# A change to a kernel

A Trainium2 kernel in Tile for eight cores. Each change is traced through the code before it is run; then its result is given, and at the end why.

## The inputs

From the reference program:

~~~python
D_MODEL = 1024
BATCH = 1
SEQ = 512
DEPTH = 1
D_RNN = D_MODEL // 2
N_RNN_BLOCKS = 8
RNN_BLOCK = D_RNN // N_RNN_BLOCKS
CONV_WIDTH = 4
CONV_LEFT = 2
LRU_C = 8.0
N_ATTN_HEADS = 8
HEAD_DIM = 64
D_ATTN = N_ATTN_HEADS * HEAD_DIM
DILATED_PATTERNS = ((128, 1), (512, 4), (2048, 16))
Q_BLOCK = 128
N_BUCKETS = 32
MAX_DISTANCE = 1024
D_MIX = D_RNN + D_ATTN
D_IN = 2 * D_RNN + 3 * D_ATTN
D_FF = 4 * D_MODEL
EPS = 1e-6
NEG_INF = -1e30
kernel_name = "hybrid_rglru_dilated_attn_block"
_drawn_inputs = setup_float32
def setup_float32(seed: int = 0) -> dict:
    key = jax.random.key(0)
    ks = jax.random.split(key, 24)
    f32 = jnp.float32
    def nrm(k, shape, s):
        return jax.random.normal(k, shape, f32) * s
    def gain(k, shape):
        return 1.0 + 0.02 * jax.random.normal(k, shape, f32)
    def lam(k):
        u = jax.random.uniform(k, (DEPTH, D_RNN), f32, minval=0.9, maxval=0.999)
        s = u ** (1.0 / LRU_C)
        return jnp.log(s) - jnp.log1p(-s)
    return {
        "x": jax.random.normal(ks[0], (BATCH, SEQ, D_MODEL), f32),
        "attn_norm_g": gain(ks[1], (DEPTH, D_MODEL)),
        "w_in": nrm(ks[2], (DEPTH, D_MODEL, D_IN), D_MODEL ** -0.5),
        "conv_w": nrm(ks[3], (DEPTH, CONV_WIDTH, D_RNN), CONV_WIDTH ** -0.5),
        "conv_b": nrm(ks[4], (DEPTH, D_RNN), 0.01),
        "lru_wa_fwd": nrm(ks[5], (DEPTH, N_RNN_BLOCKS, RNN_BLOCK, RNN_BLOCK), RNN_BLOCK ** -0.5),
        "lru_ba_fwd": nrm(ks[6], (DEPTH, D_RNN), 0.01),
        "lru_wx_fwd": nrm(ks[7], (DEPTH, N_RNN_BLOCKS, RNN_BLOCK, RNN_BLOCK), RNN_BLOCK ** -0.5),
        "lru_bx_fwd": nrm(ks[8], (DEPTH, D_RNN), 0.01),
        "lru_lam_fwd": lam(ks[9]),
        "lru_wa_bwd": nrm(ks[10], (DEPTH, N_RNN_BLOCKS, RNN_BLOCK, RNN_BLOCK), RNN_BLOCK ** -0.5),
        "lru_ba_bwd": nrm(ks[11], (DEPTH, D_RNN), 0.01),
        "lru_wx_bwd": nrm(ks[12], (DEPTH, N_RNN_BLOCKS, RNN_BLOCK, RNN_BLOCK), RNN_BLOCK ** -0.5),
        "lru_bx_bwd": nrm(ks[13], (DEPTH, D_RNN), 0.01),
        "lru_lam_bwd": lam(ks[14]),
        "rel_bias": nrm(ks[15], (N_BUCKETS, N_ATTN_HEADS), 0.5),
        "norm_rnn_g": gain(ks[16], (DEPTH, D_RNN)),
        "norm_attn_g": gain(ks[17], (DEPTH, D_ATTN)),
        "w_out": nrm(ks[18], (DEPTH, D_MIX, D_MODEL), D_MIX ** -0.5),
        "mlp_norm_g": gain(ks[19], (DEPTH, D_MODEL)),
        "w_up": nrm(ks[20], (DEPTH, D_MODEL, D_FF), D_MODEL ** -0.5),
        "w_down": nrm(ks[21], (DEPTH, D_FF, D_MODEL), D_FF ** -0.5),
        "final_norm_g": gain(ks[22], (D_MODEL,)),
    }
def setup_float32(seed=0):
    import zlib
    import numpy as np
    out = dict(_drawn_inputs(seed))
    spreads = {}
    factors = {'lru_ba_fwd': 41.056,
     'lru_bx_fwd': 31.713,
     'lru_ba_bwd': 41.651,
     'lru_bx_bwd': 30.773,
     'norm_rnn_g': 74.933,
     'norm_attn_g': 79.315,
     'mlp_norm_g': 14.172,
     'final_norm_g': 22.615}
    for name, (base, spread) in spreads.items():
        noise = np.random.default_rng([zlib.crc32(name.encode()), seed]).standard_normal(out[name].shape)
        drawn = base * np.exp(spread * noise) if base else spread * noise
        out[name] = __import__('jax').numpy.asarray(drawn.astype(out[name].dtype))
    for name, factor in factors.items():
        out[name] = (out[name] * factor).astype(out[name].dtype)
    return out
def setup_inputs():
    return {k: jnp.asarray(v).astype(jnp.bfloat16) for k, v in setup_float32(0).items()}
~~~

## The kernel

This version passes the check below.

~~~python
import math
from contextlib import ExitStack
import ml_dtypes
import numpy as np
from concourse import bass, mybir
from concourse.masks import make_identity
from concourse.libnrt import (
    CoreAddress,
    get_dma_mask_from_physical,
    logical_to_physical_core_id,
)
BF = mybir.dt.bfloat16
F32 = mybir.dt.float32
A = mybir.AluOpType
AF = mybir.ActivationFunctionType
GROUPS = [list(range(8))]
SEQ = 512
EPS = 1e-6
def input_shard_spec():
    eight = ("core_a", "core_b", "hbm")
    return {
        "conv_w": (None, None, eight),
        "conv_b": (None, eight),
        "lru_wa_fwd": (None, eight, None, None),
        "lru_wx_fwd": (None, eight, None, None),
        "lru_wa_bwd": (None, eight, None, None),
        "lru_wx_bwd": (None, eight, None, None),
        "lru_ba_fwd": (None, eight),
        "lru_bx_fwd": (None, eight),
        "lru_lam_fwd": (None, eight),
        "lru_ba_bwd": (None, eight),
        "lru_bx_bwd": (None, eight),
        "lru_lam_bwd": (None, eight),
        "rel_bias": (None, eight),
        "w_up": (None, None, "core_a"),
        "w_down": (None, "core_a", None),
    }
def bucket_table():
    d = np.arange(1024, dtype=np.int64) - 511
    n = np.abs(d)
    nf = np.maximum(n, 1).astype(np.float32)
    large = 8 + (
        np.log(nf / np.float32(8)) / np.float32(math.log(1024 / 8)) * np.float32(8)
    ).astype(np.int32)
    large = np.minimum(large, 15)
    bucket = np.where(d > 0, 16, 0) + np.where(n < 8, n, large)
    table = np.zeros((35, 1024), np.float32)
    table[bucket, np.arange(1024)] = 1.0
    count = (
        (n <= 64).astype(np.int32)
        + ((n <= 256) & (d % 4 == 0)).astype(np.int32)
        + ((n <= 1024) & (d % 16 == 0)).astype(np.int32)
    )
    rest = np.where(count > 0, np.log(np.maximum(count, 1)), -1e30).astype(np.float32)
    for i in range(32, 35):
        table[i] = rest.astype(ml_dtypes.bfloat16).astype(np.float32)
        rest = np.where(count > 0, rest - table[i], 0.0).astype(np.float32)
    return (-table).astype(ml_dtypes.bfloat16)
def kernel(tc, ins, outs):
    nc = tc.nc
    E = mybir.EngineType
    with (
        tc.sbuf_pool(name="sb", bufs=1) as sb,
        tc.sbuf_pool(name="rot", bufs=2) as rot,
        tc.psum_pool(name="ps", bufs=1) as ps,
        tc.manual_schedule(engines={E.PE, E.Activation, E.DVE, E.SP}),
    ):
        body(tc, nc, ins, outs, sb, rot, ps)
def body(tc, nc, ins, outs, sb, rot, ps):
    out = outs[0]
    V, S, G, T = nc.vector, nc.scalar, nc.gpsimd, nc.tensor
    def bank(tag, shape, dtype=F32, bufs=1):
        return ps.tile(shape, dtype, tag=tag, name=tag, bufs=bufs)
    def bt(shape, dtype=F32):
        return bank("bt", shape, dtype, 2)
    def bg(shape, dtype=F32):
        return bank("bg", shape, dtype, 2)
    sync = mybir.DependencyInfo(mybir.DependencyClass.Sync, mybir.DependencyReason.DATA)
    def after(d, first):
        tc.add_manual_dep(d.ins, first.ins.name, sync, reason="order of the DMA queue")
    ident = sb.tile([128, 128], BF, name="ident")
    make_identity(nc, ident[:])
    x = sb.tile([128, 4, 1024], BF, name="x")
    xin = ins["x"][0].rearrange("(a p) d -> p a d", p=128)
    for e, a, n in ((nc.sync, 0, 1), (S, 1, 1), (S, 2, 2)):
        e.dma_start(out=x[:, a : a + n, :], in_=xin[:, a : a + n, :])
    pr = sb.tile([16, 128], BF, name="pr")
    prg = sb.tile([8, 128], BF, name="prg")
    S.dma_start(out=pr[1:5, 0:64], in_=ins["conv_w"][0])
    S.preload_act_table_set("natural_log_exp_and_others")
    relb = sb.tile([35, 1], BF, name="relb")
    V.memset(relb[32:35, :], 1.0)
    nc.sync.dma_start(out=relb[0:32, :], in_=ins["rel_bias"][:, :])
    table_d = nc.inline_tensor(bucket_table(), name="table_d")
    table = sb.tile([35, 1024], BF, name="table")
    nc.sync.dma_start(out=table[:], in_=table_d[:])
    nc.sync.dma_start(out=prg[:], in_=ins["attn_norm_g"][0].rearrange("(a b) -> a b", a=8))
    pid = nc.sync.partition_id()
    win = sb.tile([128, 8, 5, 64], BF, name="win")
    w_in = ins["w_in"][0].rearrange("(k p) (b d) -> p b k d", p=128, b=5)
    for b in range(5):
        nc.sync.dma_start(out=win[:, :, b, :], in_=w_in[:, b, :, bass.ds(pid * 64, 64)])
    G.dma_start(out=pr[0:1, 0:64], in_=ins["conv_b"][:, :])
    for h, d in enumerate(("fwd", "bwd")):
        c = slice(64 * h, 64 * h + 64)
        G.dma_start(out=pr[5:6, c], in_=ins["lru_lam_" + d][:, :])
        G.dma_start(out=pr[6:7, c], in_=ins["lru_ba_" + d][:, :])
        G.dma_start(out=pr[7:8, c], in_=ins["lru_bx_" + d][:, :])
    G.dma_start(out=pr[8:16, :], in_=ins["mlp_norm_g"][0].rearrange("(a b) -> a b", a=8))
    gw = sb.tile([128, 2, 4], BF, name="gw")
    gwf = sb.tile([128, 2, 4], F32, name="gwf")
    for h, d in enumerate(("rnn", "attn")):
        G.dma_start(out=gw[:, h], in_=ins["norm_%s_g" % d][0].rearrange("(p q) -> p q", q=4))
    onesb = sb.tile([128, 128], BF, name="onesb")
    warm = sb.tile([128, 512], BF, name="warm")
    V.memset(warm[:], 0.0)
    V.memset(onesb[:], 1.0)
    wg = sb.tile([128, 2, 128], BF, name="wg")
    V.memset(wg[:], 0.0)
    eps = sb.tile([128, 1], F32, name="eps")
    V.memset(eps[:], EPS)
    lnhalf = sb.tile([128, 1], F32, name="lnhalf")
    V.memset(lnhalf[:], math.log(0.5))
    ones2 = sb.tile([128, 1], BF, name="ones2")
    V.memset(ones2[:], 1.0 / 512)
    diag = sb.tile([128, 5, 128], BF, name="diag")
    V.memset(diag[:], 0.0)
    xr = sb.tile([128, SEQ + 4], BF, name="xr")
    V.memset(xr[:, 0:2], 0.0)
    V.memset(xr[:, SEQ + 2 : SEQ + 4], 0.0)
    got = sb.tile([128, 1024], BF, name="got")
    G.memset(got[:], 0.0)
    tail = sb.tile([128, 4, 162], BF, name="tail")
    G.memset(tail[:], 0.0)
    identf = sb.tile([128, 128], F32, name="identf")
    V.tensor_copy(identf[:], ident[:])
    vec = sb.tile([1, 1024], F32, name="vec")
    hank = sb.tile([128, 896], F32, name="hank")
    wo = sb.tile([128, 2, 4, 1024], BF, name="wo")
    w_out = ins["w_out"][0].rearrange("(h p q) d -> h p q d", h=2, q=4)
    wup = sb.tile([128, 8, 2048], BF, name="wup")
    w_up = ins["w_up"][0].rearrange("(k p) f -> p k f", p=128)
    wdn = sb.tile([128, 16, 1024], BF, name="wdn")
    w_down = ins["w_down"][0].rearrange("(k p) f -> p k f", p=128)
    xg = sb.tile([128, 1024], BF, name="xg")
    def spread_row(name, src):
        t = sb.tile([128, 1024], BF, name=name)
        return t, nc.sync.dma_start(
            out=t[:], in_=src.rearrange("(a b) -> a b", a=1).to_broadcast([128, 1024])
        )
    def load_up(f):
        return nc.sync.dma_start(
            out=wup[:, :, 512 * f : 512 * f + 512], in_=w_up[:, :, 512 * f : 512 * f + 512]
        )
    def heat(n, tag, cols=512):
        w = bank(tag, [128, 512], F32, 2 if tag in ("bt", "bg") else 1)
        for _ in range(n):
            T.matmul(w[:, 0:cols], warm[:, 0:128], warm[:, 0:cols], start=True, stop=True)
    def heat_on(tile):
        w = bank("b3", [128, 512])
        T.matmul(w[:, 0:128], tile[:, 0:128], tile[:, 0:128], start=True, stop=True)
    heat(5, "bg")
    xt = sb.tile([128, 8, SEQ], BF, name="xt", tag="xt")
    gd = sb.tile([128, 128], BF, name="gd")
    ss = sb.tile([128, 4], F32, name="ss")
    prs = bank("b4", [128, SEQ])
    def turn(a):
        tp = bt([128, 8, 128], BF)
        for k in range(8):
            T.transpose(tp[:, k], x[:, a, 128 * k : 128 * k + 128], ident[:])
        t = slice(128 * a, 128 * a + 128)
        (S.copy if a % 2 else V.tensor_copy)(xt[:, :, t], tp[:])
    def gram(a):
        t = slice(128 * a, 128 * a + 128)
        g = bg([128, 128])
        for k in range(8):
            T.matmul(g[:], xt[:, k, t], xt[:, k, t], start=k == 0, stop=k == 7)
        V.tensor_tensor_reduce(
            gd[:], g[:], identf[:], 1.0, 0.0, op0=A.mult, op1=A.add, accum_out=ss[:, a : a + 1]
        )
    def gain(e, b):
        e.tensor_tensor(
            win[:, :, b, :], win[:, :, b, :], gin[:].unsqueeze(2).to_broadcast([128, 8, 64]), op=A.mult
        )
    for h, d in enumerate(("fwd", "bwd")):
        s = slice(64 * h, 64 * h + 64)
        nc.sync.dma_start(out=wg[s, 0, s], in_=ins["lru_wa_" + d][0, 0])
        nc.sync.dma_start(out=wg[s, 1, s], in_=ins["lru_wx_" + d][0, 0])
    nc.sync.dma_start(out=xg[:], in_=ins["x"][0][bass.ds((pid % 4) * 128, 128), :])
    nc.sync.dma_start(out=wo[:, 0], in_=w_out[0])
    turn(0)
    turn(1)
    gram(0)
    V.tensor_copy(pr[0:5, 64:128], pr[0:5, 0:64])
    turn(2)
    turn(3)
    prt = bank("b1", [128, 8], BF)
    T.transpose(prt[:], prg[:], ident[0:8, 0:8])
    gin = sb.tile([128, 8], BF, name="gin")
    V.tensor_copy(gin[:], prt[:])
    gain(V, 0)
    gain(G, 1)
    for a in range(1, 4):
        gram(a)
    prt2 = bt([128, 16], BF)
    T.transpose(prt2[:], pr[:], ident[0:16, 0:16])
    pt = sb.tile([128, 16], F32, name="pt")
    V.tensor_copy(pt[:], prt2[:])
    sp = sb.tile([128, 6], F32, name="sp")
    sp4 = sb.tile([128, 2], F32, name="sp4")
    V.tensor_scalar(sp[:, 0:1], pt[:, 5:6], -1.0, None, op0=A.mult)
    V.tensor_tensor(sp[:, 1:2], sp[:, 0:1], pt[:, 5:6], op=A.min)
    rv = sb.tile([128, 4], F32, name="rv")
    rvh = sb.tile([128, 4], BF, name="rvh")
    rvl = sb.tile([128, 4], BF, name="rvl")
    S.activation(ss[:], ss[:], AF.Ln, bias=eps[:], scale=1.0 / 1024)
    S.activation(rvh[:], ss[:], AF.Exp, scale=-0.5)
    S.activation(rv[:], ss[:], AF.Exp, scale=-0.5)
    S.activation(sp[:, 2:3], sp[:, 1:2], AF.Exp)
    S.activation(sp[:, 3:4], sp[:, 2:3], AF.Ln, bias=1.0)
    S.preload_act_table_set("gelu_apprx_tanh_and_others")
    dr = sb.tile([128, 2, 4, 128], BF, name="dr")
    def tap(t):
        V.tensor_scalar(diag[0:64, t, :], ident[0:64, :], pt[0:64, 1 + t : 2 + t], None, op0=A.mult)
        V.tensor_scalar(
            diag[64:128, 4 - t, :], ident[64:128, :], pt[64:128, 1 + t : 2 + t], None, op0=A.mult
        )
    def spread(i, v):
        V.tensor_tensor(
            dr[:, i], ident[:].unsqueeze(1).to_broadcast([128, 4, 128]),
            v[:].unsqueeze(2).to_broadcast([128, 4, 128]), op=A.mult,
        )
    tap(0)
    spread(0, rvh)
    V.tensor_tensor(rvl[:], rv[:], rvh[:], op=A.subtract)
    tap(1)
    spread(1, rvl)
    pvs = []
    for i in range(2):
        pvs.append(bank("b%d" % (2 + i), [1, 512]))
        T.matmul(pvs[i][:], relb[:], table[:, 512 * i : 512 * i + 512], start=True, stop=True)
    pa = bank("b1", [128, SEQ])
    for k in range(8):
        T.matmul(
            pa[:], win[:, k, 0:2].rearrange("p a b -> p (a b)"), xt[:, k],
            start=k == 0, stop=k == 7,
        )
        if k == 6:
            for i in range(2):
                T.matmul(
                    prs[:], onesb[:], dr[:, i].rearrange("p a t -> p (a t)"), start=i == 0, stop=i == 1
                )
    tap(2)
    tap(3)
    V.tensor_scalar(sp[:, 4:5], sp[:, 0:1], 0.0, 4.0, op0=A.max, op1=A.mult)
    V.scalar_tensor_tensor(sp4[:, 0:1], sp[:, 3:4], 4.0, sp[:, 4:5], op0=A.mult, op1=A.add)
    hb = sb.tile([128, 2], F32, name="hb")
    V.tensor_scalar(hb[:], pt[:, 6:8], 0.5, None, op0=A.mult)
    V.tensor_scalar(sp4[:, 1:2], sp4[:, 0:1], -1.0, None, op0=A.mult)
    R = sb.tile([128, SEQ], F32, name="R")
    S.copy(R[:], prs[:])
    for i in range(2):
        S.copy(vec[:, 512 * i : 512 * i + 512], pvs[i][:])
    vap = vec[:]
    nc.sync.dma_start(
        out=hank[:],
        in_=bass.AP(tensor=vap.tensor, offset=vap.offset, ap=[vap.ap[0], [1, 128], [1, 896]]),
    )
    nc.sync.dma_start(out=wo[:, 1], in_=w_out[1])
    for f in range(3):
        load_up(f)
    for b in range(2, 5):
        gain(G, b)
    G.tensor_copy(gwf[:], gw[:])
    def gain_out(q):
        return G.tensor_tensor(
            wo[:, 0, q], wo[:, 0, q], gwf[:, 0, q : q + 1].to_broadcast([128, 1024]), op=A.mult
        )
    for q in range(2):
        gain_out(q)
    pb = bank("b2", [128, SEQ])
    pvv = bank("b3", [128, 4, 64])
    halves = (slice(0, 256), slice(256, 512))
    for t in (slice(0, 258), slice(258, 512)):
        o = slice(t.start + 2, t.stop + 2)
        V.tensor_tensor(xr[0:64, o], pa[0:64, t], R[0:64, t], op=A.mult)
        V.tensor_tensor(xr[64:128, o], pa[0:64, ::-1][:, t], R[0:64, ::-1][:, t], op=A.mult)
    gt = sb.tile([64, SEQ], BF, name="gt")
    V.tensor_tensor(gt[:], pa[64:128, :], R[64:128, :], op=A.mult)
    def qk(k):
        T.matmul(
            pb[:], win[:, k, 2:4].rearrange("p a b -> p (a b)"), xt[:, k], start=k == 0, stop=k == 7
        )
    for k in range(5):
        qk(k)
    pcs = [bt([128, 256]), bt([128, 256])]
    for i in range(2):
        for t in range(5):
            o = 256 * i + t
            T.matmul(pcs[i][:], diag[:, t], xr[:, o : o + 256], start=t == 0, stop=t == 4)
    xc = sb.tile([128, SEQ], BF, name="xc")
    S.activation(xc[:, halves[0]], pcs[0][:], AF.Identity, bias=pt[:, 0:1])
    gl = sb.tile([64, SEQ], BF, name="gl")
    S.activation(gl[:], gt[:], AF.Gelu_apprx_tanh)
    V.tensor_scalar(xc[:, halves[1]], pcs[1][:], pt[:, 0:1], None, op0=A.add)
    pgr = bg([128, SEQ])
    pgi = bg([128, SEQ])
    thr = sb.tile([128, SEQ], F32, name="thr")
    for i, h in enumerate(halves):
        T.matmul(pgr[:, h], wg[:, 0], xc[:, h], start=True, stop=True)
        S.activation(thr[:, h], pgr[:, h], AF.Tanh, bias=hb[:, 0:1], scale=0.5)
        if i == 0:
            qk(5)
            qk(6)
    T.matmul(pgi[:], wg[:, 1], xc[:], start=True, stop=True)
    qk(7)
    for a in range(4):
        for k in range(8):
            T.matmul(
                pvv[:, a], xt[:, k, 128 * a : 128 * a + 128], win[:, k, 4], start=k == 0, stop=k == 7
            )
    qt = sb.tile([64, SEQ], BF, name="qt")
    V.scalar_tensor_tensor(
        qt[:].rearrange("p (a t) -> p a t", a=4),
        pb[0:64].rearrange("p (a t) -> p a t", a=4)[:, :, ::-1],
        -0.125,
        R[0:64].rearrange("p (a t) -> p a t", a=4)[:, :, ::-1],
        op0=A.mult, op1=A.mult,
    )
    kt = sb.tile([64, SEQ], BF, name="kt")
    V.tensor_tensor(kt[:], pb[64:128, :], R[64:128, :], op=A.mult)
    vv = sb.tile([128, 4, 64], BF, name="vv")
    V.tensor_tensor(vv[:], pvv[:], rv[:].unsqueeze(2).to_broadcast([128, 4, 64]), op=A.mult)
    u = sb.tile([128, SEQ], F32, name="u")
    S.activation(u[:], thr[:], AF.Tanh, bias=sp4[:, 0:1], scale=sp4[:, 0:1])
    thi = sb.tile([128, SEQ], F32, name="thi")
    S.activation(thi[:], pgi[:], AF.Tanh, bias=hb[:, 1:2], scale=0.5)
    S.preload_act_table_set("natural_log_exp_and_others")
    gx = sb.tile([128, SEQ], BF, name="gx")
    G.tensor_tensor(thi[:], thi[:], xc[:], op=A.mult)
    last_gx = G.tensor_tensor(gx[:], thi[:], xc[:], op=A.add)
    aa = sb.tile([128, SEQ], F32, name="aa")
    S.activation(aa[:], thr[:], AF.Exp, bias=sp4[:, 1:2], scale=sp4[:, 1:2])
    a2 = sb.tile([128, SEQ], F32, name="a2")
    S.activation(a2[:], aa[:], AF.Square)
    for q in range(2, 4):
        after(gain_out(q), last_gx)
    ptt = sb.tile([128, 4, SEQ], BF, name="ptt", tag="ptt")
    yr = sb.tile([64, 2, 4, 128], BF, name="yr")
    ya = sb.tile([64, 2, 4, 128], BF, name="ya")
    sc, lgs, nms, p_s, tps, dens = {}, {}, {}, {}, {}, {}
    def score(a, tag):
        sc[a] = bank(tag, [128, SEQ], F32, 2 if tag == "bg" else 1)
        T.matmul(sc[a][:], qt[:, 128 * a : 128 * a + 128], kt[:], start=True, stop=True)
    def bias(a):
        lgs[a] = rot.tile([128, SEQ], F32, name="lg", bufs=4)
        nms[a] = rot.tile([128, 1], F32, name="nm", bufs=4)
        o = 384 - 128 * a
        V.tensor_tensor_reduce(
            lgs[a][:], sc[a][:], hank[:, o : o + SEQ], 1.0, 3e38, op0=A.add, op1=A.min,
            accum_out=nms[a][:],
        )
    def expo(a):
        p_s[a] = rot.tile([128, SEQ], BF, name="p", bufs=4)
        dens[a] = rot.tile([128, 1], F32, name="den", bufs=4)
        S.activation(p_s[a][:], lgs[a][:], AF.Exp, bias=nms[a][:], scale=-1.0, accum_out=dens[a][:])
    def norm(a):
        rd = rot.tile([128, 1], F32, name="rd")
        V.reciprocal(rd[:], dens[a][:])
        V.tensor_scalar(p_s[a][:], p_s[a][:], rd[:], None, op0=A.mult)
    def turn_p(a):
        tps[a] = bt([128, 4, 128], BF)
        for k in range(4):
            T.transpose(tps[a][:, k], p_s[a][:, 128 * k : 128 * k + 128], ident[:])
    def keep_p(a, e=V.tensor_copy):
        e(ptt[:, :, 128 * a : 128 * a + 128], tps[a][:, :, ::-1])
    py = {0: bank("b4", [64, 2, 128])}
    def pv(a, i):
        for k in range(4):
            T.matmul(
                py[i][:, a % 2], vv[:, k], ptt[:, k, 128 * a : 128 * a + 128],
                start=k == 0, stop=k == 3,
            )
    score(0, "b1")
    score(1, "b2")
    bias(0)
    expo(0)
    score(2, "bg")
    bias(1)
    expo(1)
    heat(1, "b3")
    bias(2)
    score(3, "b1")
    heat_on(gx)
    bias(3)
    V.scalar_tensor_tensor(a2[:], a2[:], 1.0, u[:], op0=A.add, op1=A.mult)
    S.activation(a2[:], a2[:], AF.Ln)
    cf = sb.tile([128, SEQ], BF, name="cf")
    S.activation(cf[:], a2[:], AF.Exp, bias=lnhalf[:], scale=0.5)
    expo(2)
    expo(3)
    norm(0)
    turn_p(0)
    heat_on(p_s[0])
    keep_p(0)
    pv(0, 0)
    bb = sb.tile([128, SEQ], F32, name="bb")
    V.tensor_tensor(bb[:], cf[:], gx[:], op=A.mult)
    hh = sb.tile([128, SEQ], BF, name="hh")
    heat_on(cf)
    norm(1)
    turn_p(1)
    heat(1, "b3")
    norm(2)
    turn_p(2)
    keep_p(1, S.copy)
    norm(3)
    turn_p(3)
    V.tensor_tensor_scan(hh[:], aa[:], bb[:], 0.0, op0=A.mult, op1=A.add)
    keep_p(2, S.copy)
    pv(1, 0)
    py[1] = bank("b2", [64, 2, 128])
    py[2] = bank("b1", [64, 2, 128])
    pv(2, 1)
    pv(2, 2)
    keep_p(3, S.copy)
    pv(3, 1)
    pv(3, 2)
    S.copy(ya[:, 0, 0:2], py[0][:])
    hs = sb.tile([64, SEQ], BF, name="hs")
    V.tensor_tensor(hs[:], hh[0:64, :], hh[64:128, ::-1], op=A.add)
    hv = hs[:].rearrange("p (g t) -> p g t", g=4)
    gv = gl[:].rearrange("p (g t) -> p g t", g=4)
    V.tensor_tensor(yr[:, 0], hv, gv, op=A.mult)
    V.tensor_tensor(yr[:, 1], hv, gv, op=A.mult)
    V.tensor_copy(ya[:, 1, 0:2], ya[:, 0, 0:2])
    V.tensor_copy(ya[:, 0, 2:4], py[1][:])
    S.copy(ya[:, 1, 2:4], py[2][:])
    for q in range(4):
        V.tensor_scalar(wo[:, 1, q], wo[:, 1, q], gwf[:, 1, q : q + 1], None, op0=A.mult)
    yg = sb.tile([128, 2, 4, 128], BF, name="yg")
    fin = x
    stack = ExitStack()
    cc = stack.enter_context(
        tc.collective(
            replica_groups=GROUPS, shared_outs=[yg[:, 0], yg[:, 1], got[:], fin[:], tail[:]], sems=7
        )
    )
    sems = cc.sems
    incs = []
    for h, y in enumerate((yr, ya)):
        incs.append(
            cc.remote_dma_broadcast_einops(
                yg[:, h], y[:].rearrange("p j g t -> p (j g) t"), remote_sem=sems[6 * h],
                rearrange="R (p q) S f -> S (R p) q f", sizes=dict(q=4),
            )
        )
    trig = cc.last_trigger
    for h in range(2):
        cc.wait_inc(sems[6 * h], incs[h], acquire=[yg[:, h]])
    after(load_up(3), trig)
    gb, d = spread_row("gb", ins["final_norm_g"][:])
    after(d, trig)
    for q in range(4):
        c = slice(256 * q, 256 * q + 256)
        after(nc.sync.dma_start(out=wdn[:, :, c], in_=w_down[:, :, c]), trig)
    z = {(h, i): bank("b%d" % (1 + 2 * h + i), [128, 512]) for h in range(2) for i in range(2)}
    heat(5, "bg")
    ysq = sb.tile([128, 2, 4, 128], BF, name="ysq")
    S.activation(ysq[:, 0], yg[:, 0], AF.Square)
    S.activation(ysq[:, 1], yg[:, 1], AF.Square)
    rm = sb.tile([128, 2], F32, name="rm")
    def mix(h, i):
        for q in range(4):
            T.matmul(
                z[h, i][:], yg[:, h, q], wo[:, h, q, 512 * i : 512 * i + 512],
                start=q == 0, stop=q == 3,
            )
    def factor(h):
        pm = bank("bg", [128, 1], F32, 2)
        for q in range(4):
            T.matmul(pm[:], ysq[:, h, q], ones2[:], start=q == 0, stop=q == 3)
        S.activation(rm[:, h : h + 1], pm[:], AF.Ln, bias=eps[:])
        S.activation(rm[:, h : h + 1], rm[:, h : h + 1], AF.Exp, scale=-0.5)
    zt = sb.tile([128, 1024], F32, name="zt")
    x2b = sb.tile([128, 1024], BF, name="x2b")
    h2 = sb.tile([128, 8, 128], BF, name="h2")
    ths = {}
    def flip(q, e):
        ths[q] = bt([128, 2, 128], BF)
        for k in range(2):
            c = 256 * q + 128 * k
            T.transpose(ths[q][:, k], x2b[:, c : c + 128], ident[:])
        for k in range(2):
            g = pt[:, 8 + 2 * q + k : 9 + 2 * q + k]
            if e is S:
                S.activation(h2[:, 2 * q + k], ths[q][:, k], AF.Copy, scale=g)
            else:
                V.tensor_scalar(h2[:, 2 * q + k], ths[q][:, k], g, None, op0=A.mult)
    def half(i):
        c = slice(512 * i, 512 * i + 512)
        V.scalar_tensor_tensor(zt[:, c], z[0, i][:], rm[:, 0:1], xg[:, c], op0=A.mult, op1=A.add)
    def keep_z(q):
        c = slice(256 * q, 256 * q + 256)
        o = 256 * (q % 2)
        V.scalar_tensor_tensor(
            x2b[:, c], zq[q - 2] if q > 1 else z[1, 0][:, o : o + 256], rm[:, 1:2], zt[:, c], op0=A.mult, op1=A.add
        )
    mix(0, 0)
    factor(0)
    half(0)
    mix(1, 0)
    factor(1)
    mix(0, 1)
    half(1)
    keep_z(0)
    keep_z(1)
    zq = [z[1, 1][:, 0:256], bank("b1", [128, 256])[:]]
    def mix_q(i):
        for q in range(4):
            T.matmul(
                zq[i], yg[:, 1, q], wo[:, 1, q, 512 + 256 * i : 768 + 256 * i],
                start=q == 0, stop=q == 3,
            )
    mix_q(0)
    flip(0, S)
    mix_q(1)
    flip(1, S)
    keep_z(2)
    keep_z(3)
    flip(2, S)
    uu = sb.tile([128, 16, 128], BF, name="uu")
    pu = {}
    def up(f, js, ks):
        for j in js:
            c = 128 * (4 * f + j)
            for k in ks:
                T.matmul(pu[f][:, j], wup[:, k, c : c + 128], h2[:, k], start=k == 0, stop=k == 7)
    def act(f):
        rl = rot.tile([128, 4, 128], BF, name="rl")
        S.activation(rl[:], pu[f][:], AF.Relu)
        V.tensor_tensor(uu[:, 4 * f : 4 * f + 4], rl[:], rl[:], op=A.mult)
    pu[0] = bg([128, 4, 128])
    pu[1] = bg([128, 4, 128])
    up(0, (0,), range(6))
    flip(3, V)
    up(1, (0,), range(6))
    up(0, (0,), (6, 7))
    up(1, (0,), (6, 7))
    up(0, range(1, 4), range(8))
    x2 = sb.tile([128, 1024], F32, name="x2")
    sq = sb.tile([128, 512], BF, name="sq")
    s2 = sb.tile([128, 2], F32, name="s2")
    s2t = sb.tile([128, 2], F32, name="s2t")
    r3 = sb.tile([128, 1], F32, name="r3")
    for i, parts in enumerate(((z[1, 0][:],), zq)):
        c = slice(512 * i, 512 * i + 512)
        for j, part in enumerate(parts):
            d = slice(512 * i + 256 * j, 512 * i + 512 // len(parts) * (j + 1))
            V.scalar_tensor_tensor(x2[:, d], part, rm[:, 1:2], zt[:, d], op0=A.mult, op1=A.add)
        S.activation(sq[:], x2[:, c], AF.Square, accum_out=s2[:, i : i + 1])
    V.tensor_reduce(s2t[:, 0:1], s2[:], axis=mybir.AxisListType.X, op=A.add)
    V.tensor_scalar(s2t[:, 1:2], s2t[:, 0:1], 1.0 / 1024, EPS, op0=A.mult, op1=A.add)
    V.reciprocal(r3[:], s2t[:, 1:2])
    act(0)
    up(1, range(1, 4), range(8))
    act(1)
    for f in range(2, 4):
        pu[f] = bg([128, 4, 128])
        up(f, range(4), range(8))
        act(f)
    give = sb.tile([128, 1024], BF, name="give")
    t3 = sb.tile([128, 1024], F32, name="t3", tag="ptt")
    x3 = sb.tile([128, 1024], F32, name="x3")
    x3g = sb.tile([128, 1024], BF, name="x3g")
    sq3 = sb.tile([128, 320], BF, name="sq3")
    s3 = sb.tile([128, 4], F32, name="s3")
    s3t = sb.tile([128, 3], F32, name="s3t")
    chunks = (slice(0, 320), slice(320, 640), slice(640, 864), slice(864, 1024))
    e = 864
    last = sb.tile([128, 162], BF, name="last")
    lv = last[:, 160:162].bitcast(F32)
    res = sb.tile([128, 4, 1024], BF, name="res", tag="xt")
    def route(arm, rank):
        node = arm.logical - arm.logical % 8 + rank
        phys = logical_to_physical_core_id(node, arm.node_id_4)
        core = CoreAddress.from_physical(phys)
        return dict(
            pid=core.pnc,
            routing_id=core.rid,
            dma_engine_mask=get_dma_mask_from_physical(arm.pa.phys, phys),
        )
    def engines(arm, src, dst):
        a, b = (
            logical_to_physical_core_id(arm.logical - arm.logical % 8 + r, arm.node_id_4)
            for r in (src, dst)
        )
        return bin(get_dma_mask_from_physical(a, b)).count("1")
    pd = [bank("b%d" % (1 + q), [128, c.stop - c.start]) for q, c in enumerate(chunks)]
    out_g = out[0].rearrange("(g p) d -> p g d", p=128)
    def join(q):
        c = chunks[q]
        V.scalar_tensor_tensor(x3[:, c], got[:, c], r3[:], t3[:, c], op0=A.mult, op1=A.add)
        S.activation(
            sq3[:, 0 : c.stop - c.start], x3[:, c], AF.Square, accum_out=s3[:, q : q + 1]
        )
        V.tensor_tensor(last[:, 0:160] if q == 3 else x3g[:, c], x3[:, c], gb[:, c], op=A.mult)
    def down(q):
        c = chunks[q]
        for f in range(16):
            T.matmul(pd[q][:], uu[:, f], wdn[:, f, c], start=f == 0, stop=f == 15)
        S.copy(give[:, c], pd[q][:])
        if q == 3:
            V.scalar_tensor_tensor(t3[:, c], pd[q][:], r3[:], x2[:, c], op0=A.mult, op1=A.add)
        if q:
            join(q - 1)
        for arm in tc.SwitchCoreId([mybir.EngineType.Pool], n=128):
            me = arm.logical % 8
            if me >= 4:
                cc.remote_dma(
                    got[:, c], give[:, c], remote_sem=sems[1 + q], **route(arm, me - 4)
                )
            else:
                cc.wait_inc(sems[1 + q], engines(arm, me + 4, me), acquire=[got[:, c]])
        if q < 3:
            V.scalar_tensor_tensor(t3[:, c], pd[q][:], r3[:], x2[:, c], op0=A.mult, op1=A.add)
    def hand(dst, src):
        for arm in tc.SwitchCoreId([mybir.EngineType.Pool], n=128):
            me = arm.logical % 8
            if me in (1, 2, 3):
                cc.remote_dma(dst(me), src, remote_sem=sems[5], **route(arm, 0))
    def hand_q(q):
        c = chunks[q]
        hand(lambda me: fin[:, me, c], x3g[:, c])
    down(0)
    down(1)
    hand_q(0)
    down(2)
    hand_q(1)
    down(3)
    hand_q(2)
    V.tensor_reduce(s3t[:, 0:1], s3[:, 0:3], axis=mybir.AxisListType.X, op=A.add)
    V.tensor_scalar(s3t[:, 1:2], s3t[:, 0:1], 1.0 / 1024, EPS, op0=A.mult, op1=A.add)
    join(3)
    S.activation(s3t[:, 2:3], s3[:, 3:4], AF.Ln, bias=s3t[:, 1:2], scale=1.0 / 1024)
    S.activation(lv, s3t[:, 2:3], AF.Exp, scale=-0.5)
    hand(lambda me: tail[:, me], last[:])
    V.tensor_scalar(res[:, 0, 0:e], x3g[:, 0:e], lv, None, op0=A.mult)
    S.activation(res[:, 0, e:1024], last[:, 0:160], AF.Copy, scale=lv)
    for arm in tc.SwitchCoreId([mybir.EngineType.Pool], n=128):
        if arm.logical % 8 == 0:
            cc.wait_entry_barrier(synchronizes=[fin[:], tail[:]])
            cc.wait_inc(
                sems[5], 4 * sum(engines(arm, r, 0) for r in (1, 2, 3)), acquire=[fin[:], tail[:]]
            )
    stack.close()
    nc.sync.dma_start(out=out_g[:, 0], in_=res[:, 0])
    for g in (1, 2, 3):
        r = tail[:, g, 160:162].bitcast(F32)
        V.tensor_scalar(res[:, g, 0:e], fin[:, g, 0:e], r, None, op0=A.mult)
        S.activation(res[:, g, e:1024], tail[:, g, 0:160], AF.Copy, scale=r)
        nc.sync.dma_start(out=out_g[:, g], in_=res[:, g])
~~~

## The check

Each version is built for the chip and then run in the instruction-level simulator with its race detector on. The run must end, and the outputs must be finite and agree with the reference within bounds. A version can fail by a data race, a semaphore race, a deadlock, NaN or inf, wrong values, a read of memory that it has not written, or a refusal by the build. The simulator fills memory that was never written with NaN and refuses most reads of bytes that still belong to an earlier tile. Tile gives a tile its slot at its first write; tiles of one tag take their slots in the order in which the code first writes them, while other ready work may be reordered; a deadlock over slots is found when the kernel is built.

## Change 1, to the kernel above

~~~diff
--- before.py
+++ after.py
@@ -129,11 +129,9 @@
     V.memset(xr[:, 0:2], 0.0)
     V.memset(xr[:, SEQ + 2 : SEQ + 4], 0.0)
     got = sb.tile([128, 1024], BF, name="got")
-    G.memset(got[:], 0.0)
-    tail = sb.tile([128, 4, 162], BF, name="tail")
-    G.memset(tail[:], 0.0)
-    identf = sb.tile([128, 128], F32, name="identf")
-    V.tensor_copy(identf[:], ident[:])
+    tail = sb.tile([128, 4, 81], F32, name="tail")
+    vv = sb.tile([128, 4, 128], BF, name="vv")
+    V.memset(vv[:, :, 64:128], 1.0)
     vec = sb.tile([1, 1024], F32, name="vec")
     hank = sb.tile([128, 896], F32, name="hank")
     wo = sb.tile([128, 2, 4, 1024], BF, name="wo")
@@ -150,7 +148,7 @@
         )
     def load_up(f):
         return nc.sync.dma_start(
-            out=wup[:, :, 512 * f : 512 * f + 512], in_=w_up[:, :, 512 * f : 512 * f + 512]
+            out=wup[:, :, 256 * f : 256 * f + 256], in_=w_up[:, :, 256 * f : 256 * f + 256]
         )
     def heat(n, tag, cols=512):
         w = bank(tag, [128, 512], F32, 2 if tag in ("bt", "bg") else 1)
@@ -161,23 +159,23 @@
         T.matmul(w[:, 0:128], tile[:, 0:128], tile[:, 0:128], start=True, stop=True)
     heat(5, "bg")
     xt = sb.tile([128, 8, SEQ], BF, name="xt", tag="xt")
-    gd = sb.tile([128, 128], BF, name="gd")
     ss = sb.tile([128, 4], F32, name="ss")
     prs = bank("b4", [128, SEQ])
+    junk = {e: sb.tile([128, 1024], BF, name="junk" + e) for e in "va"}
     def turn(a):
         tp = bt([128, 8, 128], BF)
         for k in range(8):
             T.transpose(tp[:, k], x[:, a, 128 * k : 128 * k + 128], ident[:])
         t = slice(128 * a, 128 * a + 128)
         (S.copy if a % 2 else V.tensor_copy)(xt[:, :, t], tp[:])
-    def gram(a):
-        t = slice(128 * a, 128 * a + 128)
-        g = bg([128, 128])
-        for k in range(8):
-            T.matmul(g[:], xt[:, k, t], xt[:, k, t], start=k == 0, stop=k == 7)
-        V.tensor_tensor_reduce(
-            gd[:], g[:], identf[:], 1.0, 0.0, op0=A.mult, op1=A.add, accum_out=ss[:, a : a + 1]
-        )
+    def square(a):
+        if a < 2:
+            V.tensor_tensor_reduce(
+                junk["v"][:], x[:, a], x[:, a], 1.0, 0.0, op0=A.mult, op1=A.add,
+                accum_out=ss[:, a : a + 1],
+            )
+        else:
+            S.activation(junk["a"][:], x[:, a], AF.Square, accum_out=ss[:, a : a + 1])
     def gain(e, b):
         e.tensor_tensor(
             win[:, :, b, :], win[:, :, b, :], gin[:].unsqueeze(2).to_broadcast([128, 8, 64]), op=A.mult
@@ -188,11 +186,13 @@
         nc.sync.dma_start(out=wg[s, 1, s], in_=ins["lru_wx_" + d][0, 0])
     nc.sync.dma_start(out=xg[:], in_=ins["x"][0][bass.ds((pid % 4) * 128, 128), :])
     nc.sync.dma_start(out=wo[:, 0], in_=w_out[0])
+    square(0)
     turn(0)
     turn(1)
-    gram(0)
+    square(1)
     V.tensor_copy(pr[0:5, 64:128], pr[0:5, 0:64])
     turn(2)
+    square(2)
     turn(3)
     prt = bank("b1", [128, 8], BF)
     T.transpose(prt[:], prg[:], ident[0:8, 0:8])
@@ -200,9 +200,11 @@
     V.tensor_copy(gin[:], prt[:])
     gain(V, 0)
     gain(G, 1)
-    for a in range(1, 4):
-        gram(a)
-    prt2 = bt([128, 16], BF)
+    pvs = []
+    for i in range(2):
+        pvs.append(bg([1, 512]))
+        T.matmul(pvs[i][:], relb[:], table[:, 512 * i : 512 * i + 512], start=True, stop=True)
+    prt2 = bank("b2", [128, 16], BF)
     T.transpose(prt2[:], pr[:], ident[0:16, 0:16])
     pt = sb.tile([128, 16], F32, name="pt")
     V.tensor_copy(pt[:], prt2[:])
@@ -213,43 +215,34 @@
     rv = sb.tile([128, 4], F32, name="rv")
     rvh = sb.tile([128, 4], BF, name="rvh")
     rvl = sb.tile([128, 4], BF, name="rvl")
-    S.activation(ss[:], ss[:], AF.Ln, bias=eps[:], scale=1.0 / 1024)
-    S.activation(rvh[:], ss[:], AF.Exp, scale=-0.5)
-    S.activation(rv[:], ss[:], AF.Exp, scale=-0.5)
-    S.activation(sp[:, 2:3], sp[:, 1:2], AF.Exp)
-    S.activation(sp[:, 3:4], sp[:, 2:3], AF.Ln, bias=1.0)
-    S.preload_act_table_set("gelu_apprx_tanh_and_others")
     dr = sb.tile([128, 2, 4, 128], BF, name="dr")
+    def factor_in(a):
+        S.activation(ss[:, a], ss[:, a], AF.Ln, bias=eps[:], scale=1.0 / 1024)
+        S.activation(rvh[:, a], ss[:, a], AF.Exp, scale=-0.5)
+        S.activation(rv[:, a], ss[:, a], AF.Exp, scale=-0.5)
+    def spread(a):
+        n = a.stop - a.start
+        for i, v in enumerate((rvh, rvl)):
+            if i:
+                V.tensor_tensor(rvl[:, a], rv[:, a], rvh[:, a], op=A.subtract)
+            V.tensor_tensor(
+                dr[:, i, a], ident[:].unsqueeze(1).to_broadcast([128, n, 128]),
+                v[:, a].unsqueeze(2).to_broadcast([128, n, 128]), op=A.mult,
+            )
     def tap(t):
         V.tensor_scalar(diag[0:64, t, :], ident[0:64, :], pt[0:64, 1 + t : 2 + t], None, op0=A.mult)
         V.tensor_scalar(
             diag[64:128, 4 - t, :], ident[64:128, :], pt[64:128, 1 + t : 2 + t], None, op0=A.mult
         )
-    def spread(i, v):
-        V.tensor_tensor(
-            dr[:, i], ident[:].unsqueeze(1).to_broadcast([128, 4, 128]),
-            v[:].unsqueeze(2).to_broadcast([128, 4, 128]), op=A.mult,
-        )
+    factor_in(slice(0, 3))
+    square(3)
+    factor_in(slice(3, 4))
+    S.activation(sp[:, 2:3], sp[:, 1:2], AF.Exp)
+    S.activation(sp[:, 3:4], sp[:, 2:3], AF.Ln, bias=1.0)
     tap(0)
-    spread(0, rvh)
-    V.tensor_tensor(rvl[:], rv[:], rvh[:], op=A.subtract)
     tap(1)
-    spread(1, rvl)
-    pvs = []
-    for i in range(2):
-        pvs.append(bank("b%d" % (2 + i), [1, 512]))
-        T.matmul(pvs[i][:], relb[:], table[:, 512 * i : 512 * i + 512], start=True, stop=True)
-    pa = bank("b1", [128, SEQ])
-    for k in range(8):
-        T.matmul(
-            pa[:], win[:, k, 0:2].rearrange("p a b -> p (a b)"), xt[:, k],
-            start=k == 0, stop=k == 7,
-        )
-        if k == 6:
-            for i in range(2):
-                T.matmul(
-                    prs[:], onesb[:], dr[:, i].rearrange("p a t -> p (a t)"), start=i == 0, stop=i == 1
-                )
+    spread(slice(0, 3))
+    spread(slice(3, 4))
     tap(2)
     tap(3)
     V.tensor_scalar(sp[:, 4:5], sp[:, 0:1], 0.0, 4.0, op0=A.max, op1=A.mult)
@@ -257,10 +250,23 @@
     hb = sb.tile([128, 2], F32, name="hb")
     V.tensor_scalar(hb[:], pt[:, 6:8], 0.5, None, op0=A.mult)
     V.tensor_scalar(sp4[:, 1:2], sp4[:, 0:1], -1.0, None, op0=A.mult)
+    for i in range(2):
+        S.copy(vec[:, 512 * i : 512 * i + 512], pvs[i][:])
+    heat(3, "b3")
+    pa = bank("b1", [128, SEQ])
+    for k in range(8):
+        T.matmul(
+            pa[:], win[:, k, 0:2].rearrange("p a b -> p (a b)"), xt[:, k],
+            start=k == 0, stop=k == 7,
+        )
+        if k == 5:
+            for i in range(2):
+                T.matmul(
+                    prs[:], onesb[:], dr[:, i].rearrange("p a t -> p (a t)"), start=i == 0, stop=i == 1
+                )
     R = sb.tile([128, SEQ], F32, name="R")
     S.copy(R[:], prs[:])
-    for i in range(2):
-        S.copy(vec[:, 512 * i : 512 * i + 512], pvs[i][:])
+    S.preload_act_table_set("gelu_apprx_tanh_and_others")
     vap = vec[:]
     nc.sync.dma_start(
         out=hank[:],
@@ -272,12 +278,13 @@
     for b in range(2, 5):
         gain(G, b)
     G.tensor_copy(gwf[:], gw[:])
+    G.memset(got[:], 0.0)
+    G.memset(tail[:], 0.0)
     def gain_out(q):
         return G.tensor_tensor(
             wo[:, 0, q], wo[:, 0, q], gwf[:, 0, q : q + 1].to_broadcast([128, 1024]), op=A.mult
         )
-    for q in range(2):
-        gain_out(q)
+    gain_out(0)
     pb = bank("b2", [128, SEQ])
     pvv = bank("b3", [128, 4, 64])
     halves = (slice(0, 256), slice(256, 512))
@@ -291,7 +298,7 @@
         T.matmul(
             pb[:], win[:, k, 2:4].rearrange("p a b -> p (a b)"), xt[:, k], start=k == 0, stop=k == 7
         )
-    for k in range(5):
+    for k in range(4):
         qk(k)
     pcs = [bt([128, 256]), bt([128, 256])]
     for i in range(2):
@@ -310,9 +317,10 @@
         T.matmul(pgr[:, h], wg[:, 0], xc[:, h], start=True, stop=True)
         S.activation(thr[:, h], pgr[:, h], AF.Tanh, bias=hb[:, 0:1], scale=0.5)
         if i == 0:
+            qk(4)
             qk(5)
-            qk(6)
     T.matmul(pgi[:], wg[:, 1], xc[:], start=True, stop=True)
+    qk(6)
     qk(7)
     for a in range(4):
         for k in range(8):
@@ -329,8 +337,7 @@
     )
     kt = sb.tile([64, SEQ], BF, name="kt")
     V.tensor_tensor(kt[:], pb[64:128, :], R[64:128, :], op=A.mult)
-    vv = sb.tile([128, 4, 64], BF, name="vv")
-    V.tensor_tensor(vv[:], pvv[:], rv[:].unsqueeze(2).to_broadcast([128, 4, 64]), op=A.mult)
+    V.tensor_tensor(vv[:, :, 0:64], pvv[:], rv[:].unsqueeze(2).to_broadcast([128, 4, 64]), op=A.mult)
     u = sb.tile([128, SEQ], F32, name="u")
     S.activation(u[:], thr[:], AF.Tanh, bias=sp4[:, 0:1], scale=sp4[:, 0:1])
     thi = sb.tile([128, SEQ], F32, name="thi")
@@ -342,13 +349,13 @@
     aa = sb.tile([128, SEQ], F32, name="aa")
     S.activation(aa[:], thr[:], AF.Exp, bias=sp4[:, 1:2], scale=sp4[:, 1:2])
     a2 = sb.tile([128, SEQ], F32, name="a2")
-    S.activation(a2[:], aa[:], AF.Square)
-    for q in range(2, 4):
-        after(gain_out(q), last_gx)
+    last_a2 = G.tensor_tensor(a2[:], aa[:], aa[:], op=A.mult)
+    for q in range(1, 3):
+        after(gain_out(q), last_a2)
     ptt = sb.tile([128, 4, SEQ], BF, name="ptt", tag="ptt")
     yr = sb.tile([64, 2, 4, 128], BF, name="yr")
     ya = sb.tile([64, 2, 4, 128], BF, name="ya")
-    sc, lgs, nms, p_s, tps, dens = {}, {}, {}, {}, {}, {}
+    sc, lgs, nms, p_s, tps = {}, {}, {}, {}, {}
     def score(a, tag):
         sc[a] = bank(tag, [128, SEQ], F32, 2 if tag == "bg" else 1)
         T.matmul(sc[a][:], qt[:, 128 * a : 128 * a + 128], kt[:], start=True, stop=True)
@@ -362,19 +369,19 @@
         )
     def expo(a):
         p_s[a] = rot.tile([128, SEQ], BF, name="p", bufs=4)
-        dens[a] = rot.tile([128, 1], F32, name="den", bufs=4)
-        S.activation(p_s[a][:], lgs[a][:], AF.Exp, bias=nms[a][:], scale=-1.0, accum_out=dens[a][:])
-    def norm(a):
-        rd = rot.tile([128, 1], F32, name="rd")
-        V.reciprocal(rd[:], dens[a][:])
-        V.tensor_scalar(p_s[a][:], p_s[a][:], rd[:], None, op0=A.mult)
+        S.activation(p_s[a][:], lgs[a][:], AF.Exp, bias=nms[a][:], scale=-1.0)
     def turn_p(a):
         tps[a] = bt([128, 4, 128], BF)
         for k in range(4):
             T.transpose(tps[a][:, k], p_s[a][:, 128 * k : 128 * k + 128], ident[:])
     def keep_p(a, e=V.tensor_copy):
         e(ptt[:, :, 128 * a : 128 * a + 128], tps[a][:, :, ::-1])
-    py = {0: bank("b4", [64, 2, 128])}
+    py = {0: bank("b4", [128, 2, 128])}
+    rc = sb.tile([64, 4, 128], F32, name="rc")
+    def weigh(a):
+        i, g = a.start // 2, slice(a.start % 2, a.start % 2 + a.stop - a.start)
+        V.reciprocal(rc[:, a], py[i][64:128, g])
+        V.tensor_tensor(ya[:, 0, a], py[i][0:64, g], rc[:, a], op=A.mult)
     def pv(a, i):
         for k in range(4):
             T.matmul(
@@ -399,7 +406,6 @@
     S.activation(cf[:], a2[:], AF.Exp, bias=lnhalf[:], scale=0.5)
     expo(2)
     expo(3)
-    norm(0)
     turn_p(0)
     heat_on(p_s[0])
     keep_p(0)
@@ -407,37 +413,31 @@
     bb = sb.tile([128, SEQ], F32, name="bb")
     V.tensor_tensor(bb[:], cf[:], gx[:], op=A.mult)
     hh = sb.tile([128, SEQ], BF, name="hh")
-    heat_on(cf)
-    norm(1)
     turn_p(1)
     heat(1, "b3")
-    norm(2)
     turn_p(2)
     keep_p(1, S.copy)
-    norm(3)
+    pv(1, 0)
     turn_p(3)
     V.tensor_tensor_scan(hh[:], aa[:], bb[:], 0.0, op0=A.mult, op1=A.add)
     keep_p(2, S.copy)
-    pv(1, 0)
-    py[1] = bank("b2", [64, 2, 128])
-    py[2] = bank("b1", [64, 2, 128])
+    py[1] = bank("b2", [128, 2, 128])
     pv(2, 1)
-    pv(2, 2)
     keep_p(3, S.copy)
     pv(3, 1)
-    pv(3, 2)
-    S.copy(ya[:, 0, 0:2], py[0][:])
     hs = sb.tile([64, SEQ], BF, name="hs")
     V.tensor_tensor(hs[:], hh[0:64, :], hh[64:128, ::-1], op=A.add)
-    hv = hs[:].rearrange("p (g t) -> p g t", g=4)
-    gv = gl[:].rearrange("p (g t) -> p g t", g=4)
-    V.tensor_tensor(yr[:, 0], hv, gv, op=A.mult)
-    V.tensor_tensor(yr[:, 1], hv, gv, op=A.mult)
-    V.tensor_copy(ya[:, 1, 0:2], ya[:, 0, 0:2])
-    V.tensor_copy(ya[:, 0, 2:4], py[1][:])
-    S.copy(ya[:, 1, 2:4], py[2][:])
-    for q in range(4):
+    V.tensor_tensor(
+        yr[:, 0].rearrange("p g t -> p (g t)"), hs[:], gl[:], op=A.mult
+    )
+    V.tensor_copy(yr[:, 1], yr[:, 0])
+    weigh(slice(0, 2))
+    weigh(slice(2, 4))
+    V.tensor_copy(ya[:, 1], ya[:, 0])
+    V.tensor_scalar(wo[:, 0, 3], wo[:, 0, 3], gwf[:, 0, 3:4], None, op0=A.mult)
+    for q in range(3):
         V.tensor_scalar(wo[:, 1, q], wo[:, 1, q], gwf[:, 1, q : q + 1], None, op0=A.mult)
+    S.activation(wo[:, 1, 3], wo[:, 1, 3], AF.Copy, scale=gwf[:, 1, 3:4])
     yg = sb.tile([128, 2, 4, 128], BF, name="yg")
     fin = x
     stack = ExitStack()
@@ -458,7 +458,8 @@
     trig = cc.last_trigger
     for h in range(2):
         cc.wait_inc(sems[6 * h], incs[h], acquire=[yg[:, h]])
-    after(load_up(3), trig)
+    for f in range(3, 8):
+        after(load_up(f), trig)
     gb, d = spread_row("gb", ins["final_norm_g"][:])
     after(d, trig)
     for q in range(4):
@@ -578,8 +579,9 @@
     s3t = sb.tile([128, 3], F32, name="s3t")
     chunks = (slice(0, 320), slice(320, 640), slice(640, 864), slice(864, 1024))
     e = 864
-    last = sb.tile([128, 162], BF, name="last")
-    lv = last[:, 160:162].bitcast(F32)
+    last = sb.tile([128, 81], F32, name="last")
+    lc = last[:, 0:80].bitcast(BF)
+    lv = last[:, 80:81]
     res = sb.tile([128, 4, 1024], BF, name="res", tag="xt")
     def route(arm, rank):
         node = arm.logical - arm.logical % 8 + rank
@@ -604,7 +606,7 @@
         S.activation(
             sq3[:, 0 : c.stop - c.start], x3[:, c], AF.Square, accum_out=s3[:, q : q + 1]
         )
-        V.tensor_tensor(last[:, 0:160] if q == 3 else x3g[:, c], x3[:, c], gb[:, c], op=A.mult)
+        V.tensor_tensor(lc if q == 3 else x3g[:, c], x3[:, c], gb[:, c], op=A.mult)
     def down(q):
         c = chunks[q]
         for f in range(16):
@@ -646,7 +648,7 @@
     S.activation(lv, s3t[:, 2:3], AF.Exp, scale=-0.5)
     hand(lambda me: tail[:, me], last[:])
     V.tensor_scalar(res[:, 0, 0:e], x3g[:, 0:e], lv, None, op0=A.mult)
-    S.activation(res[:, 0, e:1024], last[:, 0:160], AF.Copy, scale=lv)
+    S.activation(res[:, 0, e:1024], lc, AF.Copy, scale=lv)
     for arm in tc.SwitchCoreId([mybir.EngineType.Pool], n=128):
         if arm.logical % 8 == 0:
             cc.wait_entry_barrier(synchronizes=[fin[:], tail[:]])
@@ -656,7 +658,7 @@
     stack.close()
     nc.sync.dma_start(out=out_g[:, 0], in_=res[:, 0])
     for g in (1, 2, 3):
-        r = tail[:, g, 160:162].bitcast(F32)
+        r = tail[:, g, 80:81]
         V.tensor_scalar(res[:, g, 0:e], fin[:, g, 0:e], r, None, op0=A.mult)
-        S.activation(res[:, g, e:1024], tail[:, g, 0:160], AF.Copy, scale=r)
+        S.activation(res[:, g, e:1024], tail[:, g, 0:80].bitcast(BF), AF.Copy, scale=r)
         nc.sync.dma_start(out=out_g[:, g], in_=res[:, g])
~~~

### Trace

1. Hunks in order.
 - `identf` and the early memsets of `got` and `tail` go. `tail` becomes [128,4,81] F32. `vv` becomes [128,4,128], with ones in columns 64:128.
 - `load_up` takes 256 columns.
 - `gram` becomes `square`, with two `junk` tiles.
 - `pvs` moves from b2/b3 to bg, and `prt2` from bt to b2.
 - `factor_in`/`spread` work on slices; `heat(3, "b3")` is new; the prs matmuls come at k==5; the gelu preload is later.
 - Memsets of `got`/`tail` now follow `gwf` on Pool; only `gain_out(0)` stays early.
 - The `qk` split changes; `a2` is squared on Pool.
 - `norm`/`dens` go; `py` has 128 partitions; `weigh` and `rc` are new; `py[2]` goes.
 - The `wo` scaling is redistributed; `load_up` 3..7 follow `trig`.
 - `last`/`tail` are F32 with bitcast BF parts.

2. Removed names. `identf` and `gd` were used only by `gram`, which is gone. `dens`, `norm` and `py[2]` have no remaining reader: `S.copy(ya[:, 1, 2:4], py[2][:])` is deleted too. `last_gx` is assigned and unused, which is harmless.

3. Does `wup` get fully written? `for f in range(3)` covers 0:768, and `range(3, 8)` covers 768:2048. `up(1,...)` reads 512:1024, across the two sets. All eight loads precede the reads in code order and Tile tracks them, so no column is unwritten.

4. Sum of squares. `square(0)` and `square(1)` run on DVE with bf16 inputs and an F32 `accum_out` in `ss[:,0:1]`, `ss[:,1:2]`; `square(2)` and `square(3)` run on ACT. `factor_in(slice(0, 3))` reads columns 0..2, all issued earlier; column 3 comes from `square(3)` and then `factor_in(slice(3, 4))`. The Ln scale 1/1024 matches 1024 elements per row. The in-place Ln touches only its own slice.

5. Is `dr` complete before prs? `dr[:, i, a]` has shape [128,n,128], n=3 then 1. In `spread`, i=1 first computes `rvl[:, a]`. Both spreads precede the matmuls at k==5, which read all four. `rv` and `rvh` are filled on all four columns before `vv` and `R` need them.

6. Can the fixed engine orders cycle here? PE: turns, prt, pvs, prt2, heat, pa k=0..5, prs. The prs matmuls wait for DVE's spreads, which wait for ACT's `factor_in`, which waits for DVE's `square(1)`, issued much earlier. ACT's `sp[:,1:2]` needs DVE's `pt`, which needs only prt2. The copies of `pvs` need PE work already ahead of prs. No edge returns.

7. PSUM slots. bg: heat slot 0, pvs slots 1 and 0, then pgr/pgi, whose first writes need `S.copy(vec...)`; those copies precede `S.copy(R...)`, which xr needs before pgr anyway. b1: prt, pa. b2: prt2, then pb, after `pt` is copied. b3: heat, then pvv. b4: prs, then py[0], after `S.copy(R[:], prs[:])`. bt: four turns, then pcs. The prs group opens inside the pa group, but in another bank, so neither start clears the other's written-bits.

8. Does the unnormalised attention give the same value? `lhsT` `vv[:, k]` is [128,128]: rows 0..63 of py hold the weighted sum, rows 64..127 each hold the sum of p from the same reversed `ptt`. The minimum subtracted in `expo` makes the largest p equal 1, so the reciprocal is finite. The ones columns come from `V.memset(vv[:, :, 64:128], 1.0)`, and columns 0:64 from the pvv product; no byte of `vv` is unwritten.

9. `weigh` by hand. For slice(0,2): i=0, g=0:2. For slice(2,4): i=1, g=0:2. `V.reciprocal(rc[:, a], py[i][64:128, g])` reads 64 PSUM partitions from 64 and writes SBUF from 0, the shape of shift that `kt` makes from `pb[64:128, :]`. The product has one PSUM input and one SBUF input; the Trainium skill's page on PSUM allows one PSUM tensor input per VectorE instruction. `ya` is thus filled on [:,0], then copied to [:,1].

10. The attention tail on PE and ACT. PE: turn_p(0), pv(0,0), turn_p(1), turn_p(2), pv(1,0), turn_p(3), pv(2,1), pv(3,1). turn_p(2) takes slot 0 after DVE's `keep_p(0)`; pv(1,0) needs ACT's `keep_p(1)`, which needs turn_p(1) only; turn_p(3) takes slot 1 after that. ACT's Ln of `a2` needs Pool's square and DVE's product; neither waits on these turns. Groups a=0 and a=1 share b4, but the first has ended at k=3 before the second's start. A clear of bits leaves its data.

11. Pool work. `G.tensor_tensor(a2[:], aa[:], aa[:])` has SBUF operands, legal for GpSimd. Does anything read `got` or `tail` before their later memsets? They first appear as collective outputs, long after, and the memsets are traced before it. `wo[:,0]` is scaled for q=0, q=1,2 and q=3 (DVE); `wo[:,1]` for q=0..2 on DVE and q=3 on ACT. Each once, before `mix`.

12. `last`: `lc` covers 320 bytes as 160 bf16 and `lv` covers F32 column 80; 81 × 4 = 324 bytes, as before. On receipt, `tail[:, g, 0:80].bitcast(BF)` and `tail[:, g, 80:81]` match. A bf16 pair seen as F32 takes its exponent from a finite bf16, so it shows no NaN. The wait count `4 * sum(...)` is still three hand_q transfers plus one tail.

13. Space. `junk` adds 4096 bytes, `rc` 2048, `vv` 512, against about 900 freed. Running sum: through `wdn` 114260; through `dr` 130804; through `a2` 149244; `ptt`, `yr`, `ya`, `rc` 159484; `lg`, `nm`, `p` 171788; through `ysq` 183052; through `uu` 195348; `rl`, `x2`, `sq` and smalls 202536; `give`, `x3`, `x3g`, `sq3`, smalls and `last` 211720. Padding to 32 bytes adds about 600, giving about 212320. The Trainium skill's SBUF page leaves about 208 KiB, 212992 bytes. It fits, with well under 1 KiB to spare; anything the builder keeps aside is not on the page.

14. Weighing. No race, cycle or unwritten read was found, and the arithmetic is equivalent. The riskiest new access is the read of denominators at `py[i][64:128, g]`, closed by `V.memset(vv[:, :, 64:128], 1.0)`. The thin space margin is the chief remaining doubt, as a build refusal. The forecast is that it passes.

Verdict before the run: it passes the check (chance of passing: 83 in 100).

### Result

The version passed the check.

## Why change 1 passed

A near version produced NaN or inf:

~~~text
concourse.bass_interp.WorkerFailure: Worker process crashed during simulation: 4 (exit code 1)
Worker 4 raised bass_rust.NonfiniteError: last_772 has 1 nan elements, 0.004822530864197531%
~~~

From that version to this one:

~~~diff
--- before.py
+++ after.py
@@ -130,5 +130,5 @@
     V.memset(xr[:, SEQ + 2 : SEQ + 4], 0.0)
     got = sb.tile([128, 1024], BF, name="got")
-    tail = sb.tile([128, 4, 162], BF, name="tail")
+    tail = sb.tile([128, 4, 81], F32, name="tail")
     vv = sb.tile([128, 4, 128], BF, name="vv")
     V.memset(vv[:, :, 64:128], 1.0)
@@ -580,6 +580,7 @@
     chunks = (slice(0, 320), slice(320, 640), slice(640, 864), slice(864, 1024))
     e = 864
-    last = sb.tile([128, 162], BF, name="last")
-    lv = last[:, 160:162].bitcast(F32)
+    last = sb.tile([128, 81], F32, name="last")
+    lc = last[:, 0:80].bitcast(BF)
+    lv = last[:, 80:81]
     res = sb.tile([128, 4, 1024], BF, name="res", tag="xt")
     def route(arm, rank):
@@ -606,5 +607,5 @@
             sq3[:, 0 : c.stop - c.start], x3[:, c], AF.Square, accum_out=s3[:, q : q + 1]
         )
-        V.tensor_tensor(last[:, 0:160] if q == 3 else x3g[:, c], x3[:, c], gb[:, c], op=A.mult)
+        V.tensor_tensor(lc if q == 3 else x3g[:, c], x3[:, c], gb[:, c], op=A.mult)
     def down(q):
         c = chunks[q]
@@ -648,5 +649,5 @@
     hand(lambda me: tail[:, me], last[:])
     V.tensor_scalar(res[:, 0, 0:e], x3g[:, 0:e], lv, None, op0=A.mult)
-    S.activation(res[:, 0, e:1024], last[:, 0:160], AF.Copy, scale=lv)
+    S.activation(res[:, 0, e:1024], lc, AF.Copy, scale=lv)
     for arm in tc.SwitchCoreId([mybir.EngineType.Pool], n=128):
         if arm.logical % 8 == 0:
@@ -658,6 +659,6 @@
     nc.sync.dma_start(out=out_g[:, 0], in_=res[:, 0])
     for g in (1, 2, 3):
-        r = tail[:, g, 160:162].bitcast(F32)
+        r = tail[:, g, 80:81]
         V.tensor_scalar(res[:, g, 0:e], fin[:, g, 0:e], r, None, op0=A.mult)
-        S.activation(res[:, g, e:1024], tail[:, g, 0:160], AF.Copy, scale=r)
+        S.activation(res[:, g, e:1024], tail[:, g, 0:80].bitcast(BF), AF.Copy, scale=r)
         nc.sync.dma_start(out=out_g[:, g], in_=res[:, g])
~~~

The easiest place to break is the packet `last`, which carries bf16 outputs and one F32 factor `lv`. Here it is declared `[128, 81], F32`, with `lc = last[:, 0:80].bitcast(BF)`.

The near version declares `[128, 162], BF` and stores the factor through `last[:, 160:162].bitcast(F32)`. Its message says `last_772 has 1 nan elements, 0.004822530864197531%`. 128 × 162 is 20736, and 1/20736 is that percentage, so the simulator counted the tile as bf16. The element is the low half of one F32 factor: those 16 bits are mantissa, and as bf16 they can spell an all-ones exponent. The repair changes only dtypes and views and passed: a NaN in the high half of a word would still be a NaN as F32, and a NaN among the bf16 outputs would reach `res`. The message names neither the element nor the instruction.

Where finiteness is judged on an operand read, it is in the dtype of the view through which it is read; `last[:]` in `hand(lambda me: tail[:, me], last[:])` takes no bitcast, so there it is the tile's declared dtype. As F32, the factor is judged whole, and each bf16 pair takes its exponent from a finite bf16 element. `tail`, which receives the packet, is retyped alike.

The kernel before change 1 has the same bf16 layout and passed; no line protected it, only the low bits its values happened to have. The bytes are the same either way, so harm on a chip is not expected (not run).

The trace in hindsight. Step 12 decided it: "takes its exponent from a finite bf16, so it shows no NaN". It tested only that direction; the reverse, an F32 factor judged as bf16 halves, is why the retyping matters, and the trace did not say so. Step 14 therefore ranked the denominator read first, while the near failure lay in `last`. Step 13's total recounts to 211720 raw bytes plus 600 of padding, 212320 against 212992. The pass settles its doubt about bytes the builder might keep aside.

To carry over. When a change packs an F32 value beside bf16 data in one tile, check the dtype of each view through which it is read: a bf16 view that covers the F32 value lets the simulator's finiteness check read its low half as a NaN, while an F32 view of the whole, with a bf16 view of the finite bf16 data alone, does not.
